# A change to a kernel

A Trainium2 kernel in Tile. Each change is traced through the code before it is run; then its result is given, and at the end why.

## The inputs

From the reference program:

~~~python
D_MODEL = 2048
BATCH = 1
SEQ = 512
DEPTH = 1
HEAD_DIM = 128
D_MIX = D_MODEL
FOX_HEADS = 8
NSA_HEADS = 8
NSA_KV_HEADS = 2
NSA_GROUP = NSA_HEADS // NSA_KV_HEADS
CMP_LEN = 32
CMP_STRIDE = 16
CMP_HIDDEN = 2 * HEAD_DIM
SLC_LEN = 64
SLC_TOPK = 16
WINDOW = 512
Q_BLOCK = 128
D_FF = ((8 * D_MODEL // 3 + 255) // 256) * 256
ROPE_THETA = 10000.0
NORM_EPS = 1e-6
MASK_VALUE = -1e30
SEL_BONUS = 1e6
D_IN = (3 * FOX_HEADS * HEAD_DIM + FOX_HEADS + NSA_HEADS * HEAD_DIM
        + 6 * NSA_KV_HEADS * HEAD_DIM + 3 * NSA_HEADS)
kernel_name = "hymba_fox_nsa_adaln_block"
_drawn_inputs = setup_inputs
def setup_inputs(seed: int = 0) -> dict:
    key = jax.random.key(seed)
    ks = jax.random.split(key, 24)
    f32 = jnp.float32
    nrm = lambda k, shape, s: jax.random.normal(k, shape, f32) * s
    L = DEPTH
    x = jax.random.normal(ks[0], (BATCH, SEQ, D_MODEL), f32)
    c = jax.random.normal(ks[1], (BATCH, D_MODEL), f32)
    offset = jax.random.randint(ks[2], (BATCH, 1), 0, 1024, dtype=jnp.int32)
    positions = offset + jnp.arange(SEQ, dtype=jnp.int32)[None, :]
    return {
        "x": x,
        "c": c,
        "positions": positions,
        "w_ada": nrm(ks[3], (L, D_MODEL, 6 * D_MODEL), 0.5 * D_MODEL ** -0.5),
        "b_ada": nrm(ks[4], (L, 6 * D_MODEL), 0.02),
        "norm_attn": 1.0 + nrm(ks[5], (L, D_MODEL), 0.02),
        "norm_ffn": 1.0 + nrm(ks[6], (L, D_MODEL), 0.02),
        "w_in": nrm(ks[7], (L, D_MODEL, D_IN), D_MODEL ** -0.5),
        "b_fgate": 2.0 + nrm(ks[8], (L, FOX_HEADS), 0.5),
        "cmp_pos": nrm(ks[9], (L, CMP_LEN, HEAD_DIM), 0.02),
        "w_kc1": nrm(ks[10], (L, CMP_LEN * HEAD_DIM, CMP_HIDDEN), (CMP_LEN * HEAD_DIM) ** -0.5),
        "w_kc2": nrm(ks[11], (L, CMP_HIDDEN, HEAD_DIM), CMP_HIDDEN ** -0.5),
        "w_vc1": nrm(ks[12], (L, CMP_LEN * HEAD_DIM, CMP_HIDDEN), (CMP_LEN * HEAD_DIM) ** -0.5),
        "w_vc2": nrm(ks[13], (L, CMP_HIDDEN, HEAD_DIM), CMP_HIDDEN ** -0.5),
        "beta_fox": 1.0 + nrm(ks[14], (L, FOX_HEADS * HEAD_DIM), 0.02),
        "beta_nsa": 1.0 + nrm(ks[15], (L, NSA_HEADS * HEAD_DIM), 0.02),
        "w_out": nrm(ks[16], (L, D_MIX, D_MODEL), D_MIX ** -0.5),
        "w_gate": nrm(ks[17], (L, D_MODEL, D_FF), D_MODEL ** -0.5),
        "w_up": nrm(ks[18], (L, D_MODEL, D_FF), D_MODEL ** -0.5),
        "w_down": nrm(ks[19], (L, D_FF, D_MODEL), D_FF ** -0.5),
        "final_norm": 1.0 + nrm(ks[20], (D_MODEL,), 0.02),
    }
def setup_inputs(seed=0):
    import zlib
    import numpy as np
    out = dict(_drawn_inputs(seed))
    spreads = {}
    factors = {'norm_attn': 8.0,
     'norm_ffn': 8.0,
     'cmp_pos': 8.0,
     'beta_fox': 8.0,
     'beta_nsa': 8.0,
     'final_norm': 2.878}
    for name, (base, spread) in spreads.items():
        noise = np.random.default_rng([zlib.crc32(name.encode()), seed]).standard_normal(out[name].shape)
        drawn = base * np.exp(spread * noise) if base else spread * noise
        out[name] = __import__('jax').numpy.asarray(drawn.astype(out[name].dtype))
    for name, factor in factors.items():
        out[name] = (out[name] * factor).astype(out[name].dtype)
    return out
~~~

## The kernel

This version passes the check below. Parts that the changes do not touch are left out, as marked.

~~~python
from contextlib import ExitStack
import numpy as np
import concourse.bass as bass
import concourse.tile as tile
from concourse import mybir
from concourse._compat import with_exitstack
F32 = mybir.dt.float32
F32R = mybir.dt.float32r
I32 = mybir.dt.int32
AF = mybir.ActivationFunctionType
OP = mybir.AluOpType
AX = mybir.AxisListType
P = 128
T = 512
NT = T // P
D = 2048
ND = D // P
DFF = 5632
HD = 128
FH = 8
# ... lines 21 to 27 left out
R_C, R_D, R_F, R_V = 1.0, 1.0, 1.0, 0.6
SCALE = HD ** -0.5
NCMP = 31
C_QF, C_KF, C_VF, C_FL = 0, 1024, 2048, 3072
# ... lines 32 to 58 left out
def _pi_parts():
    out, rest = [], TWO_PI
    for _ in range(3):
        e = 2.0 ** (np.floor(np.log2(rest)) - 7)
        v = np.floor(rest / e) * e
        out.append(float(v))
        rest -= v
    out.append(float(np.float32(rest)))
    return out
@with_exitstack
def hymba_block(ctx: ExitStack, tc: tile.TileContext, x, c, positions, w_ada, b_ada, norm_attn,
                norm_ffn, w_in, b_fgate, cmp_pos, w_kc1, w_kc2, w_vc1, w_vc2, beta_fox, beta_nsa,
                w_out, w_gate, w_up, w_down, final_norm, cst, out):
    nc = tc.nc
    x, out = x[0], out[0]
    w_ada, w_in, w_out = w_ada[0], w_in[0], w_out[0]
    w_gate, w_up, w_down = w_gate[0], w_up[0], w_down[0]
    w_kc1, w_kc2, w_vc1, w_vc2 = w_kc1[0], w_kc2[0], w_vc1[0], w_vc2[0]
    def pool(stack, name, bufs=1, **kw):
        return stack.enter_context(tc.tile_pool(name=name, bufs=bufs, **kw))
    con = pool(ctx, "con")
    aw = ExitStack()
    act = pool(aw, "act")
    wts = pool(aw, "wts")
    pk = ExitStack()
    ps = pool(pk, "ps", space=bass.MemoryType.PSUM)
    dram = pool(ctx, "dram", space=bass.MemoryType.DRAM)
    n_uid = [0]
    def uid(s):
        n_uid[0] += 1
        return f"{s}_{n_uid[0]}"
    SETS = {"mm": 4, "s": 3, "o": 1}
    BANKS_A = ["mm"] * 4
    BANKS_B = ["s", "s", "s", "o"]
    ctx.enter_context(tc.manual_schedule(engines={mybir.EngineType.SP}))
    def bank(tag, shape=(P, T)):
        return ps.tile(list(shape), F32, tag=tag, name=uid("ps" + tag), bufs=SETS[tag])
    def split_ap(t):
        return t.bitcast(F32)
# ... lines 98 to 101 left out
    md = ExitStack()
    mid = pool(md, "mid")
    st = ExitStack()
    early = pool(st, "early")
    st.enter_context(tc.manual_schedule())
    crow = early.tile([ND, P], F32, name="crow")
# ... lines 108 to 125 left out
    bfg = con.tile([P, FH], F32, name="bfg")
    nc.gpsimd.dma_start(bfg, b_fgate.to_broadcast([P, FH]))
    sl = con.tile([P, ND], F32, name="sl")
    se = con.tile([P, ND], F32, name="se")
    b = bank("o")
    nc.tensor.transpose(b[:, 0:ND], crow, ident[0:ND, 0:ND])
    crow = b[:, 0:ND]
    nc.scalar.activation(se, crow, AF.Exp, scale=-1.0)
# ... lines 134 to 148 left out
    def rows_of(r, tag, s):
        b = bank(tag)
        for t in range(NT):
            nc.tensor.matmul(b[:, t * P:(t + 1) * P], r[:, t:t + 1].to_broadcast([P, P]), ident,
                             start=True, stop=True)
        nc.scalar.copy(s, b)
        return s
    ssq = con.tile([P, NT], F32, name="ssq")
    ssq4 = early.tile([P, NT, 4], F32, name="ssq4")
    xT = early.tile([P, ND, T], F32, name="xT")
    tags = BANKS_A + BANKS_B
    for t in range(NT):
        for g in range(4):
            src = xtok[t, g // 2][:, g % 2, :]
            b = bank(tags[(t * 4 + g) % 8], (P, 4, P))
# ... lines 164 to 176 left out
    b = bank("s")
    nc.tensor.transpose(b[:, 0:P], rows1, ident)
    nc.vector.tensor_copy(vec[:, 0:P], b[:, 0:P])
    b = bank("s")
# ... lines 181 to 184 left out
    beta = vec[:, 128:144]
    fin = vec[:, 144:160]
    posT = vec[:, 160:192]
    rstd1 = rows_of(rstd_of(ssq, D, "rs1"), "mm", early.tile([P, T], F32, name="rstd1"))
    mod = con.tile([P, 96], F32, name="mod")
    spare, n_split = [], [0]
    def load_w(parts, ct, nk=2, extra=None, src=None, width=T, bufs=3):
        return fetch_w(parts, ct, nk, extra, src, width, bufs)()
    def fetch_w(parts, ct, nk=2, extra=None, src=None, width=T, bufs=3):
        pl = src or wts
        wr = pl.tile([P, nk, width], F32, tag="wr", name=uid("wr"), bufs=bufs)
        w = 0
        for part, n in parts:
            nc.sync.dma_start(wr[:, :, w:w + n], part(ct * nk * P, nk))
            w += n
        held = []
        def high():
# ... lines 202 to 206 left out
                wh = pl.tile([P, nk, width], F32R, tag="wh", name=uid("wh"), bufs=2)
                wl = pl.tile([P, nk, width], F32R, tag="wl", name=uid("wl"), bufs=2)
            todo = [(slice(0, w), wr[:, :, 0:w])]
            if extra is not None:
                e = extra[:, ct * nk:(ct + 1) * nk, :]
                todo.append((slice(w, w + e.shape[2]), e))
            held.extend((wh, wl, todo))
# ... lines 214 to 217 left out
        def low(sc, v):
            nc.vector.tensor_tensor(held[1][:, :, sc], v, split_ap(held[0])[:, :, sc], op=OP.subtract)
# ... lines 220 to 227 left out
        def high_now():
            early_high.append(1)
# ... lines 230 to 232 left out
    def cols(wd, c0, n):
        def f(r0, nk):
            return wd[r0:r0 + nk * P, c0:c0 + n].rearrange("(k p) n -> p k n", p=P)
        return (f, n)
    def cols2(wd, c0, step, cnt, n):
        return [cols(wd, c0 + i * step, n) for i in range(cnt)]
    def mm_ws(dst, wh, wl, k, w0, ah, al, first, last):
        w = slice(w0, w0 + P)
        nc.tensor.matmul(dst, wh[:, k, w], ah, start=first, stop=False)
        nc.tensor.matmul(dst, wh[:, k, w], al, start=False, stop=False)
        nc.tensor.matmul(dst, wl[:, k, w], ah, start=False, stop=last)
    def mm_as(dst, wh, wl, ah, al, first, last, **kw):
        nc.tensor.matmul(dst, ah, wh, start=first, stop=False, **kw)
        nc.tensor.matmul(dst, al, wh, start=False, stop=False, **kw)
        nc.tensor.matmul(dst, ah, wl, start=False, stop=last, **kw)
    def gemm(parts, a, nchunk, outs, extra=None, order=None, n_ada=0, n_cmp=0, n_att=0, k0=0, k1=None,
             hook=None, start=0, first=()):
        order = list(range(nchunk)) if order is None else order
# ... lines 251 to 257 stand in the diff
                for k in range(2):
                    i = ct * 2 + k
                    piece(wh, wl, k, a[order[i]], i == start, i == nchunk - 1)
                if 2 * n + 2 in (len(pieces) - len(pieces) % 2, 2 * len(pieces)):
                    att.run(n_att)
            if hook is not None:
                hook(ct)
    def ahead(parts, ct=0, extra=None):
        w = load_w(parts, ct, extra=extra)
        return [lambda: w]
    def bank_pieces(out):
        kind, w0, n, b = out
        def ws(wh, wl, k, ahl, first, last):
            mm_ws(b, wh, wl, k, w0, *ahl, first, last)
        def tok(t):
            ts = slice(t * P, (t + 1) * P)
            def f(wh, wl, k, ahl, first, last):
                ah, al = ahl[0][:, ts], ahl[1][:, ts]
                if kind == "as":
                    mm_as(b[t][:, 0:n], wh[:, k, w0:w0 + n], wl[:, k, w0:w0 + n], ah, al, first, last)
                else:
                    pick = [v[:, k, 0:3 * P].rearrange("p (a b) -> p a b", b=P)[:, 0::2, :]
                            if kind == "as02" else v[:, k, w0:w0 + n] for v in (wh, wl)]
                    mm_as(b[t // 2][:, t % 2, :], pick[0], pick[1], ah, al,
                          first and t % 2 == 0, last, skip_group_check=True)
            return f
        return [ws] if kind == "ws" else [tok(t) for t in range(NT)]
    class Attention:
        def __init__(self):
            self.queue, self.wait, self.pv, self.credit = [], [], None, 0.0
        def step(self):
            if self.pv is not None:
# ... lines 290 to 295 left out
            if self.queue:
                it = self.queue.pop(0)
                it[0]()
                self.wait.append(it)
# ... lines 300 to 311 left out
    side_ada, side_cmp = [], []
    def pump(side, n):
        while n and side:
            try:
                next(side[0])
                n -= 1
            except StopIteration:
                side.pop(0)
    def ada_block(pl, sec, j, width=512, nj=2):
        acc = pl.tile([P, width], F32, tag="acc", name=uid("acc"), bufs=1)
        c0 = sec * D + j * width
        src = w_ada[:, c0:c0 + width].rearrange("(q p) n -> p q n", p=P)
        n = width // P
        for q0 in range(0, ND, nj):
            wr = wts.tile([P, nj, width], F32, tag="wr", name=uid("ad"), bufs=3)
            nc.sync.dma_start(wr, src[:, q0:q0 + nj, :])
            for q in range(nj):
                s = sl[:, q0 + q:q0 + q + 1]
                if q0 + q == 0:
                    nc.vector.tensor_scalar(acc, wr[:, q, :], s, None, op0=OP.mult)
                else:
                    nc.vector.scalar_tensor_tensor(acc, wr[:, q, :], s, acc, op0=OP.mult, op1=OP.add)
            yield
        b = bank("s")
        for i in range(n):
            nc.tensor.matmul(b[:, i:i + 1], acc[:, i * P:(i + 1) * P], one_col, start=True, stop=True,
                             skip_group_check=True)
        m0 = sec * ND + j * n
        nc.vector.tensor_tensor(mod[:, m0:m0 + n], b[:, 0:n], b_mod[:, m0:m0 + n], op=OP.add)
    a_vec = con.tile([P, 2, ND], F32, name="a_vec")
    def scale_vec(which, i0, n):
        s0 = (1 if which == 0 else 4) * ND + i0
        nv = n_attn if which == 0 else n_ffn
        nc.vector.scalar_tensor_tensor(a_vec[:, which, i0:i0 + n], mod[:, s0:s0 + n], 1.0,
                                       nv[:, i0:i0 + n], op0=OP.add, op1=OP.mult)
    def act_tile(name, i):
        h = act.tile([P, T], F32R, tag="ah", name=uid(name + "h"), bufs=ND)
        l = act.tile([P, T], F32R, tag="al", name=uid(name + "l"), bufs=ND)
        return h, l
    def modulate(which, i, src, rb, pl):
        return modulate_b(*modulate_a(which, i, src, rb, pl))
    def modulate_a(which, i, src, rb, pl):
        sh = mod[:, (0 if which == 0 else 3) * ND + i:(0 if which == 0 else 3) * ND + i + 1]
        t = pl.tile([P, T], F32, tag="mt", name=uid("mt"), bufs=2)
        nc.vector.scalar_tensor_tensor(t, src, a_vec[:, which, i:i + 1], rb, op0=OP.mult, op1=OP.mult)
        h, l = act_tile("u", i)
        nc.scalar.activation(h, t, AF.Identity, bias=sh)
        return h, l, t, sh
    def modulate_b(h, l, t, sh):
        nc.vector.scalar_tensor_tensor(l, t, sh, split_ap(h), op0=OP.add, op1=OP.subtract)
        return h, l
    cosT = sinT = None
    def tables():
# ... lines 365 to 371 left out
        for dst, turn in ((sinT, 0.0), (cosT, 0.25)):
# ... lines 373 to 377 left out
            nc.vector.tensor_scalar(kk, kk, MAGIC, None, op0=OP.subtract)
# ... lines 379 to 391 left out
    S0 = [bank(t) for t in BANKS_B]
    S1 = [bank("mm") for _ in range(3)]
    p_qn = [cols(w_in, C_QN, 512)]
    p_cmp = [cols(w_in, C_KC, 512)]
    p_s1 = [cols(w_in, C_KS, 256), cols(w_in, C_KW, 128)]
    part = None
    u = []
    NJ = ND // 2
    HJ = NJ // 2
# ... lines 401 to 406 left out
    def unit(w, k, i, n, m, outs):
        return lambda: bank_pieces(("ws", m * P, P, outs[m]))[0](w[0], w[1], k, u[i], i == 0, i == n - 1)
    def units(w, pr, outs, n):
        return [unit(w, k, 2 * pr + k, n, m, outs) for k in range(2) for m in range(len(outs))]
    def keep_half():
# ... lines 412 to 418 left out
        S0[:] = [bank(t) for t in BANKS_B]
    xsp = dram.tile([ND, P, T], F32, name="xsp")
# ... lines 421 to 428 left out
    tiles, accs, rows, sums, halves, fetched, todo = {}, {}, {}, {}, {}, {}, []
# ... lines 430 to 432 left out
    while step < SLOTS + 8 or todo:
        j, r = divmod(step, 8)
        if j < NJ:
            tiles[step] = early.tile([P, 2, T], F32, tag="adw", name=uid("ad"), bufs=ADW)
            for i, sec in ((0, 1), (1, 0)):
                c0 = sec * D + j * 256
                nc.sync.dma_start(tiles[step][:, :, i * 256:(i + 1) * 256],
                                  w_ada[:, c0:c0 + 256].rearrange("(q p) n -> p q n", p=P)[:, 2 * r:2 * r + 2, :])
# ... lines 441 to 444 left out
        i = AT.get(r, 3) if j < NJ else AT_END.get(r, 3)
        if 1 < j <= NJ and i < len(fetched[j - 1]):
            w = fetched[j - 1][i]()
            halves.setdefault(j - 1, []).append(w)
            pr = 2 * (j - 1 - HJ) + i // 2
            if j > HJ and i != 1:
                todo += units(w, pr, S0, ND)
# ... lines 452 to 464 left out
        if 0 <= n < SLOTS and on_pe(n):
            jj, q = n // 8, 2 * (n % 8) + 1
            first = n == 0 or not on_pe(n - 1)
            if first:
                rows[jj] = bank("mm")
            nc.tensor.matmul(rows[jj], sl[:, q:q + 1].to_broadcast([P, P]), tiles[n][:, 1, :],
                             start=first, stop=not on_pe(n + 1))
# ... lines 472 to 476 left out
        if n is not None:
            jj = n // 8
            sums[jj] = bank("mm")
            for av, one in ((rows.pop(jj), one_col[0:1, :]), (accs.pop(jj), one_col)):
                for i in range(4):
                    nc.tensor.matmul(sums[jj][:, i:i + 1], av[:, i * P:(i + 1) * P], one,
                                     start=one is not one_col and i == 0, stop=one is one_col,
                                     skip_group_check=True)
        n = due(step, 1)
        if n is not None:
            jj = n // 8
            for k2, sec in ((0, 1), (1, 0)):
                m0 = sec * ND + 2 * jj
# ... lines 490 to 496 left out
        if n is not None:
            u.extend([modulate_b(*h) for h in pend])
            jj = n // 8
            if jj == 0:
                halves[0].append(fetched[0][1]())
            if jj < HJ:
                todo += units(halves[jj][0], jj, S0, ND // 2) + units(halves[jj][1], jj, S1, ND)
            if jj == HJ - 1:
                todo.append(keep_half)
        n = due(step, 3 if step < SLOTS else 2)
        if n is not None and n // 8 >= HJ:
            todo += units(halves[n // 8][1], n // 8, S1, ND)
        for _ in range(3 if step >= 8 * HJ + LAGS[3] else 1 + (len(todo) > KEEP)):
# ... lines 510 to 514 left out
        if step == SLOTS + 6:
            z_first = [fetch_w(p_qn, HJ + i) for i in range(3)]
            w = z_first[0]()
            z_first[0] = lambda w=w: w
    for i in range(ND):
        nc.sync.dma_start(xsp[i], xT[:, i, :])
    st.close()
    at = ExitStack()
    pa = pool(at, "pa")
    pb = pool(at, "pb")
    ca = pa.tile([P, K_ALL - K_CM], F32, name="ca")
    cmask, cneg = ca[:, 0:P], ca[:, P:]
    def sc_tile(name):
        return pa.tile([P, T], F32, tag="sc", name=uid(name), bufs=5)
    def pair(tag, bufs, name, shape=(P, T)):
        return (pa.tile(list(shape), F32R, tag=tag + "h", name=uid(name + "h"), bufs=bufs),
                pa.tile(list(shape), F32R, tag=tag + "l", name=uid(name + "l"), bufs=bufs))
    def roped(src, dst, scale, ct, snt, n):
        sw = sc_tile("sw")[:, 0:n]
        r = sc_tile("r")[:, 0:n]
        nc.scalar.activation(sw[0:64], src[64:128], AF.Copy, scale=scale)
        nc.scalar.activation(sw[64:128], src[0:64], AF.Copy, scale=scale)
        nc.vector.scalar_tensor_tensor(r, src, scale, ct, op0=OP.mult, op1=OP.mult)
# ... lines 538 to 541 left out
        nc.vector.tensor_tensor(l, r, split_ap(h), op=OP.subtract)
    def evac_pair(src, dst, scale=None):
        h, l = dst
        if scale is None:
            nc.scalar.copy(h, src)
            nc.vector.tensor_tensor(l, src, split_ap(h), op=OP.subtract)
        else:
            nc.scalar.activation(h, src, AF.Copy, scale=scale)
            nc.vector.scalar_tensor_tensor(l, src, scale, split_ap(h), op0=OP.mult, op1=OP.subtract)
# ... lines 551 to 558 left out
    def v_banks():
        return [bank("mm", (P, 2, 256)) for _ in range(2)]
# ... lines 561 to 565 left out
    def q_tmp(name):
        return pa.tile([P, T], F32, tag="qh", name=uid(name), bufs=6)
    kch = pa.tile([P, 2, 32], F32R, name="kch")
    kcl = pa.tile([P, 2, 32], F32R, name="kcl")
    vch = pa.tile([P, 2, P], F32R, name="vch")
    vcl = pa.tile([P, 2, P], F32R, name="vcl")
    def compress(which, w1, w2d):
        hb = bank("s", (P, 256))
        for s in range(2):
# ... lines 575 to 580 left out
            for g in range(2):
                raw = q_tmp("cr").rearrange("p (l b) -> p l b", b=32)
# ... lines 583 to 587 left out
            for l0 in range(16 * s, 16 * s + 16, 2):
                wr = sc_tile("w1")
                nc.sync.dma_start(wr.rearrange("p (l n) -> p l n", n=256),
                                  w1[l0 * P:(l0 + 2) * P, :].rearrange("(l p) n -> p l n", p=P))
                w = pair("k", 6, "w1")
# ... lines 593 to 601 left out
        ht = pa.tile([P, 2, 2, 32], F32, name=f"ht{which}")
        nc.vector.memset(ht, 0.0)
        g1 = q_tmp("g1")[0:63, 0:256]
        g2 = q_tmp("g2")[0:63, 0:256]
        nc.scalar.copy(g1, hb[0:63])
        nc.vector.tensor_tensor(g2, g1, g1, op=OP.mult)
        nc.vector.tensor_scalar(g2, g2, 0.044715 * GC, GC, op0=OP.mult, op1=OP.add)
        nc.vector.tensor_tensor(g2, g2, g1, op=OP.mult)
        nc.scalar.activation(g2, g2, AF.Tanh)
        nc.vector.tensor_scalar(g2, g2, 1.0, 0.5, op0=OP.add, op1=OP.mult)
        nc.vector.tensor_tensor(g2, g1, g2, op=OP.mult)
        yield
        b = bank("s", (P, 2, 64))
# ... lines 615 to 618 left out
        if which == 0:
            b = bank("s", (P, 2, 32))
            for m in range(2):
                nc.tensor.matmul(b, w2[:, m, :], ht[:, m], start=m == 0, stop=m == 1)
            sw = q_tmp("kcsw")[:, 0:64].rearrange("p (g b) -> p g b", b=32)
            kr = pa.tile([P, 2, 32], F32, name="kcr")
# ... lines 625 to 632 left out
            nc.vector.tensor_tensor(kcl, kr, split_ap(kch), op=OP.subtract)
        else:
            for g in range(2):
                b = bank("s", (P, P))
                for m in range(2):
                    hr = pa.tile([P, 4, 32], F32, tag="hr", name=uid("hr"), bufs=1)
# ... lines 639 to 642 left out
        yield
    def z_qn(g, nxt, **kw):
        Z = [bank("mm") for _ in range(4)]
        gemm([cols(w_in, C_QN + 512 * g, 512)], u, ND, [("ws", i * P, P, Z[i]) for i in range(4)], **kw)
        w = nxt()
        if g == 0:
            for i in range(4):
                nc.vector.tensor_tensor(part[:, i, :], part[:, i, :], Z[i], op=OP.add)
        for i in range(4):
            qn[4 * g + i] = pair("q", 6, "qn")
            roped(part[:, i, :] if g == 0 else Z[i], qn[4 * g + i], SCALE, cosT, sinT, T)
        return w
    wsm = pa.tile([P, T], F32, tag="osum", name="wsm").rearrange("p (k n) -> p k n", n=32)
# ... lines 656 to 662 stand in the diff
    bks = [bank("mm", (P, 288)) for _ in range(NT)]
    gemm(p_v0, u, ND, [("as", 0, 288, bks)], extra=wsm, n_cmp=7, first=w_v0)
    p_v1 = cols2(w_in, C_VS + P, 256, 3, P)
    w_v1 = ahead(p_v1)
    tri = sc_tile("tri")
    nc.sync.dma_start(tri, cst[:, K_TRI:K_TRI + T])
    zsm = pa.tile([P, NT, 32], F32, name="zsm")
    vn = {0: v_tiles()}
    for t in range(NT):
        nc.scalar.copy(zsm[:, t, :], bks[t][:, 256:288])
        evac_pair(bks[t][:, 0:256], (vn[0][0][:, t, :], vn[0][1][:, t, :]))
    lf = pa.tile([P, NT, 8], F32, name="lf")
    la = pa.tile([P, NT, 8], F32, name="la")
    lb = pa.tile([P, NT, 8], F32, name="lb")
    nc.vector.tensor_tensor(lf, zsm[:, :, 0:8], bfg[:, None, :].to_broadcast([P, NT, 8]), op=OP.add)
    nc.scalar.activation(la, lf, AF.Abs)
    nc.scalar.activation(la, la, AF.Exp, scale=-1.0)
    nc.scalar.activation(la, la, AF.Ln, bias=1.0)
    nc.vector.tensor_scalar(lb, lf, 0.0, None, op0=OP.min)
    nc.vector.tensor_tensor(lf, lb, la, op=OP.subtract)
    gate = pa.tile([P, NT, 24], F32, name="gate")
    nc.scalar.activation(gate, zsm[:, :, 8:32], AF.Exp, scale=-1.0)
    nc.vector.tensor_scalar(gate, gate, 1.0, None, op0=OP.add)
    nc.vector.reciprocal(gate, gate)
    b = bank("s")
    for t in range(NT):
        nc.tensor.matmul(b[0:8, t * P:], lf[:, t, :], tri[:, 0:T - t * P],
                         start=t == 0, stop=t == NT - 1)
    cumd = dram.tile([8, 4, T], F32, name="cumd")
    cum = [pa.tile([8, T], F32R, tag="sc", name=f"cum{i}", bufs=5) for i in range(4)]
    nc.scalar.copy(cum[0], b[0:8, :])
    nc.vector.tensor_tensor(cum[1], b[0:8, :], split_ap(cum[0]), op=OP.subtract)
    for i in range(2):
        nc.vector.tensor_scalar(cum[2 + i], split_ap(cum[i]), -1.0, None, op0=OP.mult)
    for i in range(4):
        nc.gpsimd.dma_start(cumd[:, i, :], split_ap(cum[i]))
# ... lines 699 to 705 stand in the diff
        box = {}
        def score(t):
            def f():
                n = (t + 1) * P
                qs = slice(t * P, n)
                s = bank("s")[:, 0:n]
                nc.tensor.matmul(s, qp[0][:, qs], kp[0][:, 0:n], start=True, stop=False)
                nc.tensor.matmul(s, qp[0][:, qs], kp[1][:, 0:n], start=False, stop=False)
                nc.tensor.matmul(s, qp[1][:, qs], kp[0][:, 0:n], start=False, stop=bias is None)
                if bias is not None:
                    L, R, r0 = bias
                    nc.tensor.matmul(s, L[r0:r0 + 4, qs], R[r0:r0 + 4, 0:n], start=False, stop=True)
                nc.vector.tensor_tensor(s[:, qs], s[:, qs], cs[:, K_NEG:K_NEG + P], op=OP.add)
                mx = pa.tile([P, 1], F32, tag="mx", name=uid("mx"), bufs=4)
                ls = pa.tile([P, 1], F32, tag="ls", name=uid("ls"), bufs=4)
# ... lines 721 to 724 left out
                if gcol is not None:
# ... lines 726 to 729 left out
        def flip(t):
            def f():
# ... lines 732 to 734 left out
                tb = bank("s", (P, NT, P))
# ... lines 736 to 739 left out
        def pv():
            if first:
                obank["o"] = bank("o")
                if pre is not None:
                    pre(obank["o"])
            n = 3 * NT
            for i, (vi, pi, k) in enumerate([(vi, 0, k) for k in range(NT) for vi in range(2)]
                                            + [(0, 1, k) for k in range(NT)]):
                nc.tensor.matmul(obank["o"][:, k * P:], vp[vi][:, k, v0:v0 + P],
                                 box["hl"[pi]][:, 4 * k:3 * k + NT, :], start=first and pre is None and i == 0,
                                 stop=pv_done is not None and i == n - 1)
            if pv_done is not None:
                pv_done(obank["o"])
        return [(score(t), flip(t), pv if t == NT - 1 else None) for t in range(NT)]
    def head_out(grp, h):
        def f(ob):
# ... lines 756 to 758 left out
            if h == 0:
                osum[grp] = [pa.tile([P, T], F32, tag="osum", name=f"osum{grp}")]
                nc.scalar.activation(osum[grp][0], ob, AF.Square)
# ... lines 762 to 764 left out
            if grp == 0 and h == FH - 1:
                osum[grp].append(sq)
            else:
                nc.gpsimd.tensor_tensor(osum[grp][0], osum[grp][0], sq, op=OP.add)
        return f
    def sum_rstd(tiles, n, tag, name, b=None):
        b = bank(tag) if b is None else b
        for i, a in enumerate(tiles):
            for t in range(NT):
                nc.tensor.matmul(b[:, t:t + 1], a[:, t * P:(t + 1) * P], one_col, start=i == 0 and t == 0,
                                 stop=i == len(tiles) - 1, skip_group_check=True)
        return rstd_of(b[:, 0:NT], n, name)
    def nsa_items(g):
        box = {}
        def score(t):
            def f():
                qs = slice(t * P, (t + 1) * P)
                sb = bank("s", (P, 4, 32))
# ... lines 783 to 791 left out
                m4 = pa.tile([P, 4], F32, tag="m4", name=uid("m4"), bufs=2)
                nc.vector.tensor_reduce(m4, p, axis=AX.X, op=OP.max)
                nc.vector.tensor_tensor(p, p, m4.unsqueeze(2).to_broadcast([P, 4, 32]), op=OP.subtract)
# ... lines 795 to 803 left out
        def flip(t):
            def f():
# ... lines 806 to 808 left out
                tb = bank("s", (P, P))
# ... lines 810 to 829 left out
    bkk = bank("mm")
    gemm(p_v1, u, ND, [("ws", P, P, bkk), ("as02", 0, 2 * P, bks)], n_ada=1, n_att=R_C, first=w_v1)
    w_q1 = ahead([cols(w_in, C_QN + 512, 512)])
# ... lines 833 to 835 left out
    p_qk = [[cols(w_in, c + 256 * pr, 256) for c in (C_QF, C_KF)] for pr in range(4)]
    w_qk = z_qn(1, lambda: ahead(p_qk[0]), n_ada=1, n_att=R_D, first=w_q1)
# ... lines 838 to 841 left out
    def mix_chunk(src, i, rb):
        (nc.gpsimd if i >= FH or i % 2 else nc.vector).tensor_tensor(src, src, rb, op=OP.mult)
        h, l = act_tile("y", i)
        nc.scalar.activation(h, src, AF.Copy, scale=beta[:, i:i + 1])
        nc.vector.scalar_tensor_tensor(l, src, beta[:, i:i + 1], split_ap(h), op0=OP.mult, op1=OP.subtract)
        y[i] = (h, l)
    def reload(i):
        o = sc_tile("or")
        nc.sync.dma_start(o, osp[i])
        return o
    def mix_nsa():
        while "r" not in rs_n:
            yield
        rb = rows_of(rs_n["r"], "s", q_tmp("rbn"))
        yield
        for h in range(NH):
            mix_chunk(reload(8 + h), 8 + h, rb)
            yield
# ... lines 860 to 869 stand in the diff
        for i in range(2):
            q = pair("q", 6, "qf")
            evac_pair(Z[i], q, SCALE)
            k = pair("k", 6, "kf")
            evac_pair(Z[2 + i], k)
            qk.append((q, k))
        bks = v_banks()
        gemm(p_vf, u, ND, [("as2", 0, 256, bks)], n_ada=1, n_att=R_V,
             hook=mix_hook if pr == 3 else None, first=w_vf)
        if pr < 3:
            w_qk = ahead(p_qk[pr + 1])
        vf = v_evac(bks)
        if pr % 2 == 0:
            L = mid.tile([P, T], F32R, tag="cos", name=uid("L"))
            R = mid.tile([P, T], F32R, tag="sin", name=uid("R"))
            nc.vector.memset(split_ap(L), 1.0)
            nc.vector.memset(split_ap(R), 1.0)
            for i in range(4):
                h = 2 * pr + i
                nc.gpsimd.dma_start(split_ap(L)[32 * i:32 * i + 2, :], cumd[h, 0:2, :])
                nc.gpsimd.dma_start(split_ap(R)[32 * i + 2:32 * i + 4, :], cumd[h, 2:4, :])
        if pr == 0:
            att.queue.append((lambda: None,
                              lambda: rs_n.update(r=sum_rstd(osum[1], NH * HD, "s", "rsn")), None))
        for i in range(2):
            h = 2 * pr + i
            att.queue += branch_items(qk[i][0], qk[i][1], vf, i * P, None, (L, R, 32 * (h % 4)),
# ... lines 897 to 918 stand in the diff
    fs = ExitStack()
    ring1 = pool(fs, "ring1", side="right", reuse_waits="tile")
    rs = ExitStack()
    res = pool(rs, "res", side="right", reuse_waits="tile")
    wo = ExitStack()
    pf = sqp = pool(wo, "pf")
    hT = [res.tile([P, T], F32, name=f"hT{i}") for i in range(ND)]
    hsd = [dram.tile([P, T], F32, name=f"hsd{i}") for i in range(ND)]
    def add_sq(src, i, acc, name):
        if i == 0:
            acc["t"] = sqp.tile([P, T], F32, tag="osum", name=name)
            nc.scalar.activation(acc["t"], src, AF.Square)
            return
# ... lines 932 to 935 left out
        else:
            sum_tok(acc, sq, False, i == ND - 1)
    def sum_tok(acc, a, first, last):
        for t in range(NT):
            nc.tensor.matmul(acc["b"][:, t:t + 1], a[:, t * P:(t + 1) * P], one_col, start=first and t == 0,
                             stop=last, skip_group_check=True)
    def res_add(i0, Z, sec, acc, name):
        for m in range(len(Z)):
            i = i0 + m
            nc.vector.scalar_tensor_tensor(hT[i], Z[m], mod[:, sec * ND + i:sec * ND + i + 1], hT[i],
                                           op0=OP.mult, op1=OP.add)
            if acc is not None:
                add_sq(hT[i], i, acc, name)
    KG, NG, HT = ND // 2, DFF // 256, T // 2
# ... lines 950 to 954 left out
    def w_load(s):
        g, k = divmod(s, KG)
        c = slice(g * HT, (g + 1) * HT)
        raw[s] = ring1.tile([P, 4, HT], F32, tag="raw", name=uid("raw"), bufs=6)
        nc.sync.dma_start(raw[s][:, 0:2, :], wu_v[:, :, k, c])
        nc.sync.dma_start(raw[s][:, 2:4, :], wg_v[:, :, k, c])
    def w_sums(s):
        f, t = raw[s], ring1.tile([P, 4, HT], F32, tag="sum", name=uid("sum"), bufs=2)
        nc.vector.tensor_tensor(t[:, 0:2, :], f[:, 1:3, :], f[:, 0:1, :].to_broadcast([P, 2, HT]), op=OP.add)
        nc.vector.tensor_tensor(t[:, 2, :], t[:, 0, :], f[:, 2, :], op=OP.add)
        nc.vector.tensor_tensor(t[:, 3, :], t[:, 2, :], f[:, 3, :], op=OP.add)
        sums[s] = t
    def x_high(s):
        hx[s] = ring1.tile([P, 3, HT], F32R, tag="hx", name=uid("hx"), bufs=3)
        nc.scalar.copy(hx[s], raw[s][:, 1:4, :])
    def x_low(s):
        lx[s] = ring1.tile([P, 3, HT], F32R, tag="lx", name=uid("lx"), bufs=4)
        nc.scalar.activation(lx[s], raw[s][:, 1:4, :], AF.Copy, scale=-1.0)
        nc.gpsimd.dma_start(split_ap(lx[s]), raw[s][:, 1:4, :], accum_op=OP.add)
# ... lines 974 to 976 left out
    def s_split(s):
# ... lines 978 to 980 left out
        nc.vector.tensor_tensor(ls[s], sums[s], split_ap(hs[s]), op=OP.subtract)
    V, tmix, ur = {}, {}, {}
    def u_raw(k):
        ur[k] = []
        for i in (k, k + KG):
            dst = hT[i] if k < 5 else ev.tile([P, T], F32, tag="ev", name=uid("ur"), bufs=6)
            nc.vector.scalar_tensor_tensor(dst, hT[i], a_vec[:, 1, i:i + 1], rb, op0=OP.mult, op1=OP.mult)
            ur[k].append(dst.rearrange("p (a b) -> p a b", b=HT))
    def u_mix(k, eng):
        a, b = ur[k]
        t = ring2.tile([P, 4, HT], F32, tag="tmix", name=uid("tmix"), bufs=2)
        eng.tensor_tensor(t[:, 0, :], a[:, 1, :], a[:, 0, :], op=OP.subtract)
        eng.tensor_tensor(t[:, 3, :], b[:, 1, :], t[:, 0, :], op=OP.subtract)
        eng.tensor_tensor(t[:, 2, :], b[:, 1, :], a[:, 1, :], op=OP.subtract)
        eng.tensor_tensor(t[:, 1, :], t[:, 3, :], b[:, 0, :], op=OP.subtract)
        tmix[k] = t
    def u_split(k):
# ... lines 998 to 1001 left out
        sa, sb = (mod[:, 3 * ND + i:3 * ND + i + 1] for i in (k, k + KG))
        for lo, n, v, sh in ((0, 1, a[:, 0:1, :], sa), (1, 2, b, sb), (3, 2, t[:, 0:2, :], None),
                            (5, 1, t[:, 2:3, :], dsh[:, k:k + 1]), (6, 1, t[:, 3:4, :], sb)):
            d = slice(lo, lo + n)
            if sh is None:
                nc.scalar.copy(h[:, d, :], v)
                nc.vector.tensor_tensor(l[:, d, :], v, split_ap(h)[:, d, :], op=OP.subtract)
            else:
                nc.scalar.activation(h[:, d, :], v, AF.Identity, bias=sh)
                nc.vector.scalar_tensor_tensor(l[:, d, :], v, sh, split_ap(h)[:, d, :], op0=OP.add, op1=OP.subtract)
# ... lines 1012 to 1034 left out
    def evac(g):
        g2, g1, u1, u2 = (ev_tile() for _ in range(4))
        tt = nc.vector.tensor_tensor
        nc.scalar.copy(g2, B["P1"])
        tt(g1, g2, B["P2"], op=OP.add)
        tt(g2, g2, B["P6"], op=OP.subtract)
        tt(u1, g2, B["P7"], op=OP.add)
        tt(g2, g2, B["P5"], op=OP.subtract)
        tt(u2, B["P5"], u1, op=OP.subtract)
        tt(g2, g2, B["P3"], op=OP.add)
        tt(u1, u1, B["P4"], op=OP.add)
        return g, g1, g2, u1, u2
    def glu(g, g1, g2, u1, u2):
        nc.scalar.activation(g1, g1, AF.Silu)
        nc.scalar.activation(g2, g2, AF.Silu)
        nc.vector.scalar_tensor_tensor(u1, u1, -1.0, g1, op0=OP.mult, op1=OP.mult)
        nc.vector.tensor_tensor(u2, u2, g2, op=OP.mult)
# ... lines 1052 to 1086 stand in the diff
    nc.vector.tensor_tensor(dsh, mod[:, 3 * ND + KG:4 * ND], mod[:, 3 * ND:3 * ND + KG], op=OP.subtract)
    r2 = rstd_of(hsum["b"][:, 0:NT], D, "rs2")
# ... lines 1089 to 1096 stand in the diff
    ev = pool(es, "ev", reuse_waits="tile")
    ring2 = pool(us, "ring2", reuse_waits="tile")
    upool = [pool(us, "u0", reuse_waits="tile")]
    ada5, acc5 = {}, {}
    def ada_load(n):
        j, q = divmod(n, 4)
        ada5[n] = ring2.tile([P, 4, HT], F32, tag="tmix", name=uid("ad"), bufs=2)
        c = slice(5 * D + j * HT, 5 * D + (j + 1) * HT)
        nc.sync.dma_start(ada5[n], w_ada[q * T:(q + 1) * T, c].rearrange("(q p) n -> p q n", p=P))
    def ada_add(n, i):
        j, q = n // 4, 4 * (n % 4) + i
        w, s1 = ada5[n][:, i, :], sl[:, q:q + 1]
        if q == 0:
            acc5[j] = ring2.tile([P, HT], F32, tag="acc", name=uid("acc"), bufs=2)
# ... lines 1111 to 1113 left out
    def ada_sum(j):
# ... lines 1115 to 1119 left out
        m0 = 5 * ND + 2 * j
        nc.vector.tensor_tensor(mod[:, m0:m0 + 2], b[:, 0:2], b_mod[:, m0:m0 + 2], op=OP.add)
    rb = ps2.tile([P, T], F32, tag="y", name=uid("py"), bufs=8)
    for t in range(NT):
        nc.tensor.matmul(rb[:, t * P:(t + 1) * P], r2[:, t:t + 1].to_broadcast([P, P]), ident, start=True, stop=True)
    w_sums(3)
# ... lines 1126 to 1133 left out
    for s in range(S):
        g, k = divmod(s, KG)
        if s + 6 < S:
            w_load(s + 6)
        if s + 3 < KG:
            u_raw(s + 3)
            if s + 3 == KG - 1:
                rs.close()
                upool.append(pool(us1, "u1", side="right", reuse_waits="tile"))
# ... lines 1143 to 1148 left out
        if 4 <= s + 3 < S:
            x_low(s + 3)
        if 3 <= s + 2 < S:
            x_high(s + 2)
            if s + 2 > 3:
                w_sums(s + 2)
# ... lines 1155 to 1162 left out
        if k == KG - 1 and s < S - 1:
# ... lines 1164 to 1167 left out
            late.append(lambda e=e: glu(*e))
# ... lines 1169 to 1171 left out
    ft = ExitStack()
    hT = []
# ... lines 1174 to 1176 left out
    hT += [hp.tile([P, T], F32, name=f"hU{i}") for i in range(5)]
    wts = region("wts2")
    pf = region("pf2")
    f_pool = {("h", 0): region("fh0")}
    sqp = region("hp1")
    hT += [sqp.tile([P, T], F32, name=f"hU{i}") for i in range(5, ND)]
# ... lines 1183 to 1190 left out
    def banks4():
        which[0] ^= 1
        return [bank(t) for t in (BANKS_B if which[0] else BANKS_A)]
    def h_tile(i):
        r = pf.tile([P, T], F32, tag="hr", name=uid("hr"), bufs=8)
# ... lines 1196 to 1202 left out
        nc.vector.tensor_tensor(l, r, split_ap(h), op=OP.subtract)
        return h, l
    w_first = [fetch_w([cols(w_down, 0, 512)], 0)]
# ... lines 1206 to 1211 left out
    ms.close()
    kk.close()
    pk = ExitStack()
    ps = pool(pk, "ps3", space=bass.MemoryType.PSUM, reuse_waits="tile")
    a += [h_tile(i) for i in range(6, 12)]
    for p, ph in enumerate(phases):
# ... lines 1218 to 1220 left out
        for g in range(4):
            Z = banks4()
            def hook(ct):
                if p == 0 and ct == 2:
                    for i in range(4 * g, 4 * g + 4):
                        nc.sync.dma_start(hT[i], hsd[i])
                if p == 3 and g == 3 and ct == 2:
                    fsum["b"] = bank("o")
                    sum_tok(fsum, fsum["t"], True, False)
                if nxt and (ct % 2 or nk < 12):
                    b.append(h_tile(nxt.pop(0)))
            gemm([cols(w_down[P * ph[0]:], 512 * g, 512)], a, nk, [("ws", m * P, P, Z[m]) for m in range(4)],
                 hook=hook, first=w_first if p == 0 and g == 0 else ())
            res_add(4 * g, Z, 5, fsum if p == 3 else None, "fsum")
        a = b
    rf = rstd_of(fsum["b"][:, 0:NT], D, "rs3")
    for i in range(ND):
        nc.scalar.activation(hT[i], hT[i], AF.Copy, scale=fin[:, i:i + 1])
    for t in range(NT):
        for g in range(4):
            b = bank(tags[(t * 4 + g) % 8])
            for i in range(4):
                nc.tensor.transpose(b[:, i * P:(i + 1) * P], hT[4 * g + i][:, t * P:(t + 1) * P], ident)
            ot = pf.tile([P, T], F32, tag="hr", name=uid("ot"), bufs=8)
            if g % 2:
                nc.vector.tensor_scalar(ot, b, rf[:, t:t + 1], None, op0=OP.mult)
            else:
                nc.scalar.activation(ot, b, AF.Copy, scale=rf[:, t:t + 1])
# ... lines 1249 to 1252 left out
_INS = ["x", "c", "positions", "w_ada", "b_ada", "norm_attn", "norm_ffn", "w_in", "b_fgate", "cmp_pos",
        "w_kc1", "w_kc2", "w_vc1", "w_vc2", "beta_fox", "beta_nsa", "w_out", "w_gate", "w_up", "w_down",
        "final_norm"]
def kernel(**inputs):
# ... lines 1257 to 1260 left out
    for name in _INS + ["cst"]:
        a = _constants() if name == "cst" else np.ascontiguousarray(inputs[name])
        arrays[f"in_{name}_dram"] = a
        args.append(nc.dram_tensor(f"in_{name}_dram", a.shape, mybir.dt.from_np(a.dtype),
                                   kind="ExternalInput").ap())
    args.append(nc.dram_tensor("out_0_dram", (1, T, D), F32, kind="ExternalOutput").ap())
# ... lines 1267 to 1270 left out
~~~

## The check

Each version is built for the chip and then run in the instruction-level simulator with its race detector on. The run must end, and the outputs must be finite and agree with the reference within bounds. A version can fail by a data race, a semaphore race, a deadlock, NaN or inf, wrong values, a read of memory that it has not written, or a refusal by the build. The simulator fills memory that was never written with NaN and refuses most reads of bytes that still belong to an earlier tile. Tile gives a tile its slot at its first write; tiles of one tag take their slots in the order in which the code first writes them, while other ready work may be reordered; a deadlock over slots is found when the kernel is built.

## Change 1, to the kernel above

~~~diff
--- before.py
+++ after.py
@@ -251,7 +251,7 @@
         for ct in range(k0 // 2, (nchunk if k1 is None else k1) // 2):
             i = ct - k0 // 2
             wh, wl = first[i]() if i < len(first) else load_w(parts, order[2 * ct] // 2, extra=extra)
-            pump(side_ada, n_ada)
+            pump(side_ada, n_ada(ct) if callable(n_ada) else n_ada)
             pump(side_cmp, n_cmp if ct > 1 else ct)
             pieces = [x for o in outs for x in bank_pieces(o)]
             for n, piece in enumerate(pieces):
@@ -656,7 +656,7 @@
     nc.sync.dma_start(wsm[:, :, 0:8], w_in[:, C_FL:C_FL + 8].rearrange("(k p) n -> p k n", p=P))
     nc.sync.dma_start(wsm[:, :, 8:32], w_in[:, C_GN:C_GN + 24].rearrange("(k p) n -> p k n", p=P))
     p_v0 = cols2(w_in, C_VS, 512, 2, P)
-    w_v0 = z_qn(0, lambda: ahead(p_v0, extra=wsm), k0=ND // 2, start=ND // 2, first=z_first)
+    w_v0 = z_qn(0, lambda: ahead(p_v0, extra=wsm) + ahead(p_v0, 1, extra=wsm), k0=ND // 2, start=ND // 2, first=z_first)
     nc.sync.dma_start(ca, cst[:, K_CM:])
     side_cmp.append(compress(0, w_kc1, w_kc2))
     side_cmp.append(compress(1, w_vc1, w_vc2))
@@ -699,7 +699,7 @@
     pump(side_cmp, 1000)
     spare.append(mid)
     todo_ada = [(sec, j) for sec in (2, 3, 4) for j in range(4)]
-    side_ada.extend(ada_block(pa, sec, j) for sec, j in todo_ada[:9])
+    side_ada.extend(ada_block(pa, sec, j) for sec, j in todo_ada[:10])
     osp = dram.tile([FH + NH, P, T], F32, name="osp")
     osum = {}
     def branch_items(qp, kp, vp, v0, gcol, bias, pv_done, obank, first, pre=None):
@@ -860,10 +860,11 @@
     side_mix = [mix_nsa()]
     def mix_hook(ct):
         if ct >= 1:
-            pump(side_mix, 1 if ct == 1 else 2)
+            pump(side_mix, 1)
     for pr in range(4):
         Z = [bank("mm") for _ in range(4)]
-        gemm(p_qk[pr], u, ND, [("ws", i * P, P, Z[i]) for i in range(4)], n_ada=1, n_att=R_F, first=w_qk)
+        gemm(p_qk[pr], u, ND, [("ws", i * P, P, Z[i]) for i in range(4)],
+             n_ada=lambda ct: 1 + (pr > 1 and ct % 2), n_att=R_F, first=w_qk)
         p_vf = [cols(w_in, C_VF + 256 * pr, 256)]
         w_vf = ahead(p_vf)
         qk = []
@@ -897,22 +898,54 @@
                                       head_out(0, h), {}, True)
     while "r" not in rs_n:
         att.step()
-    pump(side_mix, 1000)
     def out_group(i0, n, tags):
         Z = [bank(t) for t in tags[:n]]
-        return [cols(w_out, i0 * P, n * P)], y, ND, [("ws", m * P, P, Z[m]) for m in range(n)]
+        return p_out[i0], y, ND, [("ws", m * P, P, Z[m]) for m in range(n)]
     order = list(range(8, 16)) + list(range(8))
-    g0 = out_group(0, 4, BANKS_A)
-    gemm(*g0, order=order, n_ada=1, n_att=1.25, k1=8)
+    groups = [(0, 4, BANKS_A), (4, 2, BANKS_B), (6, 4, BANKS_A), (10, 4, BANKS_B), (14, 2, BANKS_A)]
+    p_out = {i0: [cols(w_out, i0 * P, n * P)] for i0, n, _ in groups}
+    def load_out(i0, ct):
+        return load_w(p_out[i0], order[2 * ct] // 2)
+    def products(g, ct, w):
+        gemm(*g, order=order, k0=2 * ct, k1=2 * ct + 2, first=[lambda: w])
+    g0 = out_group(*groups[0])
+    gemm(*g0, order=order, n_ada=1, n_att=1.25, k1=8, hook=lambda ct: pump(side_mix, 2 if ct == 0 else 1000))
+    w1 = [load_out(4, ct) for ct in range(2)]
     att.drain()
-    rb = rows_of(sum_rstd(osum[0], FH * HD, "o", "rsf"), "o", q_tmp("rbf"))
-    fox = order[8:]
-    def fox_hook(ct):
-        for h in fox[2 * ct:2 * ct + 2]:
-            mix_chunk(reload(h), h, rb)
-    g1 = out_group(4, 2, BANKS_B)
-    gemm(*g1, order=order, n_ada=1, k1=8, hook=fox_hook)
     pump(side_ada, 1000)
+    ms = ExitStack()
+    ms.enter_context(tc.manual_schedule())
+    fox = {h: reload(h) for h in range(4)}
+    r = sum_rstd(osum[0], FH * HD, "o", "rsf")
+    g1 = out_group(*groups[1])
+    products(g1, 0, w1[0])
+    rb = rows_of(r, "o", q_tmp("rbf"))
+    w1.append(load_out(4, 2))
+    products(g1, 1, w1[1])
+    def fox_pair(h):
+        for i in (h, h + 1):
+            nc.vector.tensor_tensor(fox[i], fox[i], rb, op=OP.mult)
+        for i in (h, h + 1):
+            y[i] = act_tile("y", i)
+            nc.scalar.activation(y[i][0], fox[i], AF.Copy, scale=beta[:, i:i + 1])
+        for i in (h, h + 1):
+            nc.vector.scalar_tensor_tensor(y[i][1], fox[i], beta[:, i:i + 1], split_ap(y[i][0]),
+                                           op0=OP.mult, op1=OP.subtract)
+        if h + 5 < FH:
+            for i in (h + 4, h + 5):
+                fox[i] = reload(i)
+    fox_pair(0)
+    w1.append(load_out(4, 3))
+    products(g1, 2, w1[2])
+    fox_pair(2)
+    w0 = [load_out(0, 4)]
+    products(g1, 3, w1[3])
+    fox_pair(4)
+    w0.append(load_out(0, 5))
+    products(g0, 4, w0[0])
+    fox_pair(6)
+    w0.append(load_out(0, 6))
+    products(g0, 5, w0[1])
     spare.clear()
     at.close()
     md.close()
@@ -1052,35 +1085,47 @@
         nc.gpsimd.dma_start(hd[g][:, :, 0:HT], u1)
         nc.gpsimd.dma_start(hd[g][:, :, HT:], u2)
     hsum = {"n": 14}
-    side_ada.extend(ada_block(pf, sec, j) for sec, j in todo_ada[9:])
-    for i0, n, g in ((0, 4, g0), (4, 2, g1), (6, 4, BANKS_A), (10, 4, BANKS_B), (14, 2, BANKS_A)):
-        k0 = 8 if i0 < 6 else 0
-        if i0 >= 6:
-            g = out_group(i0, n, g)
-        def x_hook(ct):
-            if ct == k0 // 2 + 2:
+    side_ada.extend(ada_block(pf, sec, j) for sec, j in todo_ada[10:])
+    w, owed = w0[2], None
+    starts = [6, 4, 0, 0, 0]
+    n_ada = {4: range(4, 8), 6: range(8), 10: range(5), 14: (2,)}
+    for n_grp, (i0, n, tags_) in enumerate(groups):
+        g = (g0, g1)[n_grp] if n_grp < 2 else out_group(i0, n, tags_)
+        c0 = starts[n_grp]
+        for ct in range(c0, 8):
+            if ct < 7:
+                nw = load_out(i0, ct + 1)
+            elif n_grp < 4:
+                nw = load_out(groups[n_grp + 1][0], starts[n_grp + 1])
+            pump(side_ada, ct in n_ada.get(i0, ()))
+            products(g, ct, w)
+            w = nw
+            if ct == c0 and owed is not None:
+                owed()
+            if ct == (7 if i0 == 0 else c0 + 2):
                 for i in range(i0, i0 + n):
                     nc.sync.dma_start(hT[i], xsp[i])
-            if i0 == 10 and 2 <= ct < 8:
-                w_load(ct - 2)
+            if i0 == 10 and ct >= 3:
+                w_load(ct - 3)
             if i0 == 14:
-                if ct == 2:
-                    hsum["b"] = bank("s")
-                    sum_tok(hsum, hsum["t"], True, False)
-                if 1 <= ct < 3:
-                    w_sums(ct - 1)
-                if 1 <= ct < 4:
-                    x_high(ct - 1)
-                if 1 <= ct < 5:
-                    x_low(ct - 1)
+                if ct == 0:
+                    w_load(5)
+                if ct in (1, 2, 5):
+                    w_sums({1: 0, 2: 1, 5: 2}[ct])
+                if ct in (1, 3, 5):
+                    x_high(ct // 2)
+                if ct in (2, 4, 6, 7):
+                    x_low((2, 4, 6, 7).index(ct))
                 if 3 <= ct < 5:
                     s_split(ct - 3)
                 if ct == 5:
-                    w_sums(2)
-        gemm(*g, order=order, k0=k0, hook=x_hook, n_ada=1)
-        res_add(i0, [o[3] for o in g[3]], 2, hsum, "hsum")
-        for i in range(i0, i0 + n):
-            nc.gpsimd.dma_start(hsd[i], hT[i])
+                    hsum["b"] = bank("s")
+                    sum_tok(hsum, hsum["t"], True, False)
+        def owed(i0=i0, n=n, g=g):
+            res_add(i0, [o[3] for o in g[3]], 2, hsum, "hsum")
+            for i in range(i0, i0 + n):
+                nc.gpsimd.dma_start(hsd[i], hT[i])
+    owed()
     pump(side_ada, 1000)
     scale_vec(1, 0, ND)
     dsh = con.tile([P, KG], F32, name="dsh")
@@ -1089,8 +1134,6 @@
     pk.close()
     wo.close()
     aw.close()
-    ms = ExitStack()
-    ms.enter_context(tc.manual_schedule())
     kk = ExitStack()
     ps2 = pool(kk, "ps2", space=bass.MemoryType.PSUM, reuse_waits="tile")
     es, us, us1 = ExitStack(), ExitStack(), ExitStack()
~~~

### Trace

1. Hunks in order.
   - `gemm` accepts a callable `n_ada`.
   - `w_v0` becomes two prefetched weights (tags `wr`, `wh`, `wl` of `wts`).
   - Ten ada blocks instead of nine go to `pa`.
   - `mix_hook` pumps 1. The qk gemm pumps `1 + (pr > 1 and ct % 2)`.
   - The output projection is rewritten: `groups`, `load_out`, `products`, an early `ms` manual schedule, fox chunks (tag `sc`), and g1 and g0 chunks (banks `s`, `mm`, `o`).
   - The group loop is rewritten with `n_ada`, `owed`, `w_load`, `x_high`, `x_low` and `hsum["b"]`.
   - The later opening of `ms` is removed.

2. Callable `n_ada`. For `pr` 0 and 1, `1 + False` is 1. For `pr` 2 and 3 the count alternates 1 and 2. `pump` decrements an int or a bool, so both work. The lambda reads `pr` while that trip is still running, so it reads the right one.

3. `w_v0`. Do two `ahead` calls fit `wh`, bufs=2? Both come after the z gemm, whose weight tiles are all used by then. `gemm` takes `first[0]` at ct=0 and `first[1]` at ct=1, and loads chunk 2 only after chunk 0's products. `wsm` is loaded before both. This closes.

4. Ten blocks. `ada_block` has `range(0, 16, 2)`, which is 8 yields, and its ending (`b = bank("s")`, matmuls, add to `mod`) runs on the 9th `next`. `pump` does not decrement on StopIteration, so that ending costs no pump. Pumps available: 8 (v1), 8 (z_qn 1), 8+8+12+12 (qk), 32 (vf) and 4 (first output gemm), which is 92 against 80. `pump(side_ada, 1000)` then empties the list in any case. `todo_ada[10:]` is (4,2) and (4,3), so no block is lost.

5. `y` before use. With `r` present, the pr=3 hook pumps seven times: once for `rb`, then y[8..13]. Output ct=0 reads y[8] and y[9], its hook adds y[14] and y[15], and later hooks drain the rest. `r` comes from an item queued at pr=0, and the step loop guards only the point after it. The attention order lines are partly left out. The printed lines give chunks in time if `r` is there by pr=3.

6. Weight slots under manual order. `w1` holds chunks 0 and 1. Each later load stands after a product that frees a slot: load 2 after `products(g1, 0)`, load 3 after product 1, `load_out(0, 4)` after product 2, `load_out(0, 5)` after product 3, `load_out(0, 6)` after `products(g0, 4)`. At the loop's start only `w0[2]` is unread, so `load_out(0, 7)` has a slot. At ct=7 the load is (4, 4), matching `starts` = [6, 4, 0, 0, 0]. This closes.

7. Fox chunks. Tag `sc` has 5 slots. Reloads 0 to 3 take four. Inside `fox_pair(0)` reload 4 takes the fifth, and reload 5 needs chunk 0's release, whose readers were issued just above. `rb` sits in tag `qh`. `rows_of(r, "o", ...)` needs the single `o` bank after `rstd_of` has read it, and that read precedes. `products(g0, 4)` reads y[0] and y[1], made by `fox_pair(0)`. `products(g0, 5)` reads y[2] and y[3]. This closes.

8. Accumulation flags. `products` passes one chunk with nchunk 16, so `i == start` is true only at ct=0 and stop only at ct=7. Each bank's group starts once, as the Trainium skill's PSUM page asks of the first matmul in a group.

9. Ring work in group 14. `w_load(ct - 3)` at ct 3..7 of group 10 loads 0..4, and `w_load(5)` follows at group 14 ct=0, giving six `raw` tiles for bufs=6. Sums 0 and 1 are split at ct 3 and 4 before `w_sums(2)` at ct 5. High parts 0, 1, 2 come at ct 1, 3, 5, and low parts 0..3 at 2, 4, 6, 7, with `lx` bufs=4. Counts fit.

10. Bank tags in the loop. Tag `s` has 3 banks, `o` 1, `mm` 4. Group (10, 4, BANKS_B) holds `s, s, s, o`, so all three `s` banks belong to its Z from the first write at ct=0 until `owed()`, which for this group runs after ct=0 of group 14. Can any other `bank("s")` be first written inside that interval? The candidates are the ends of the two remaining ada blocks.

11. Pumps in the loop. `n_ada = {4: range(4, 8), 6: range(8), 10: range(5), 14: (2,)}`; i0=0 gives none.
   - Group 4: pumps 1 to 4 (ct 4..7).
   - Group 6: pumps 5 to 12. Pump 8 gives block (4,2)'s eighth yield at ct=3. Pump 9 at ct=4 ends that block with `bank("s")` and does the first step of (4,3). g1's two `s` banks were passed to `owed()` at ct=0, so a bank is available.
   - Group 10: pumps 13 to 17 at ct 0..4. Pump 16 at ct=3 is block (4,3)'s eighth yield. Pump 17 at ct=4 enters its ending: `b = bank("s")`, then `nc.tensor.matmul(b[:, i:i + 1], ...)`.

12. Does a slot come free for it? The three `s` slots hold Z[0..2] of group 10, written at ct 0..3. Their readers are the `res_add` instructions, which need the matmuls of ct 4..7. The ada matmul is issued ahead of `products(g, 4, w)` on TensorE. Could it be moved later? `ms.enter_context(tc.manual_schedule())` is now open from before the fox section, and the printed `ms.close()` stands far below, in the down projection, so the code's order holds here. TensorE waits for an `s` slot; the slot waits for `res_add`; `res_add` waits for matmuls queued behind on TensorE. The cycle is closed.

13. Comparison with the older count: 4 + 4 + 8 = 16 pumps before group 10, so a block ended at group 10 ct=0, ahead of Z's first write, and the next at group 14 ct=0. Neither fell within Z's life.

14. `hsum["b"] = bank("s")` at group 14 ct=5 follows `owed()` of group 10 at ct=0, so that one has a slot.

15. Forecast. The weight, fox and ring rotations close by their counts. The certain fault is the seventeenth ada pump, at group 10 ct=4, which asks for a fourth `s` bank while three unfinished accumulations own all of them in fixed order. A deadlock over slots, seen when the kernel is built, is expected first.

Verdict before the run: it deadlocks (chance of passing: 5 in 100).

### Result

The version deadlocked.

~~~text
DeadlockException: Deadlock detected!
Tile pss_1670_9150 (needed by I-9151, InstMatmult from kernel.py::337) is waiting for a slot of tag 's' of pool 'ps' (bufs=3); all of that tag's slots are held by pss_1642_8977, pss_1643_8978, pss_1644_8979.
Tile wh_1673_9185 (needed by I-9187, InstTensorCopy from kernel.py::215) is waiting for a slot of tag 'wh' of pool 'wts' (bufs=2); all of that tag's slots are held by wh_1663_9109, wh_1668_9146.
Tile wr_1686_9284 (needed by I-9285, InstDMACopy from kernel.py::198) is waiting for a slot of tag 'wr' of pool 'wts' (bufs=3); all of that tag's slots are held by wr_1672_9183, wr_1676_9216, wr_1680_9249.
If the tiles on a line above must be live at the same time, raise bufs= for their tag or give some of them another tag.
  line 1310, in kernel: with tile.TileContext(nc) as tc:
~~~

## Trying a fix

Steps 11 and 12 found it: `pss_1670_9150` is the bank of pump 17, held off by group 10's `pss_1642_8977`, `pss_1643_8978` and `pss_1644_8979`; the `wh` and `wr` lines follow. The ending must come after `owed()`, where the pump at `14: (2,)` already stands.

~~~diff
--- before.py
+++ after.py
@@ -1089,5 +1089,5 @@
     w, owed = w0[2], None
     starts = [6, 4, 0, 0, 0]
-    n_ada = {4: range(4, 8), 6: range(8), 10: range(5), 14: (2,)}
+    n_ada = {4: range(4, 8), 6: range(8), 10: range(4), 14: (2,)}
     for n_grp, (i0, n, tags_) in enumerate(groups):
         g = (g0, g1)[n_grp] if n_grp < 2 else out_group(i0, n, tags_)
~~~

Sixteen pumps now precede group 14, the sixteenth being block (4,3)'s eighth yield. Its ending falls at group 14 ct=2, after `owed()` at ct=0 has issued the readers of all three `s` banks; `hsum["b"]` then takes another at ct=5. Group 14 itself uses `mm`, and the section of `mod` that `scale_vec` reads is complete before it. The risk left is a fault in group 14 or in the left-out ring code that the deadlock hid. Chance of passing: 85 in 100.

The patched version passed the check.

The run confirms that the deadlock is gone and that it hid no second fault the check can find; the patched version was not run on a chip. The patch cures the fault. It keeps the change's other lines, gives up one pump in group 10, and brings the last block's ending to a pump that found an empty list before. The word "must" before the patch is too strict: an ending ahead of the first writes of group 10's Z, where one stood before the change, would have a slot as well.

## Why change 1 failed

The deciding rule is the stated one that a tile gets its slot at its first write: under a fixed order, that write must not stand, in its engine's order, ahead of work which the slot's present owners still need. Before the change, this loop was outside `ms`, and its pumps put the endings at a group's ct=0, before that group's own accumulators were first written.

On a chip. The build stops while the instructions are being ordered, so no program exists and nothing reaches a chip.

The trace in hindsight. The forecast before the run was right, and steps 10 to 12 decided it. The counts hold: 92 pumps against 80, and 4 + 8 + 5 = 17 in the loop up to group 10, ct 4. Step 13's older counts agree with the code. Step 5 rested partly on left-out lines ("if `r` is there by pr=3"); the patched version keeps `pump(side_mix, 1)` and passed. Step 7 likewise relied on the left-out body of `rstd_of`.

To carry over. When side work that ends by claiming a tile is paced by a pump count inside a manual schedule, count the pump on which it ends, and check that a slot of its tag is free there or is freed by work ordered ahead of it.
